# A change to a kernel

A Trainium2 kernel in Tile for eight cores. Each change is traced through the code before it is run; then its result is given, and at the end why.

## The inputs

From the reference program:

~~~python
D_MODEL = 1024
BATCH = 1
SEQ = 512
DEPTH = 1
CHUNK = 64
MEM_LEN = 256
HEAD_DIM = 64
SB_HEADS = 8
SB_WIDTH = SB_HEADS * HEAD_DIM
POOL_WINDOWS = (2, 4, 8, 16)
POOL_GROUPS = 4
POOL_GROUP_DIM = 64
POOL_WIDTH = POOL_GROUPS * POOL_GROUP_DIM
X_HEADS = 4
X_WIDTH = X_HEADS * HEAD_DIM
N_BRANCH = 3
IN_COLS = 3 * SB_WIDTH + POOL_WIDTH + X_WIDTH + N_BRANCH * D_MODEL
Q_BLOCK = 128
N_GROUPS = 4
EXPERTS_PER_GROUP = 4
N_EXPERTS = N_GROUPS * EXPERTS_PER_GROUP
TOP_K = 2
EXPERT_FF = 512
EPS = 1e-6
kernel_name = "stickbreak_pool_memxattn_hiermoe_trunk"
_drawn_inputs = setup_float32
def setup_float32(seed: int = 0) -> dict:
    key = jax.random.key(0)
    ks = jax.random.split(key, 24)
    f = jnp.float32
    L, D = DEPTH, D_MODEL
    def nrm(k, shape, fan_in):
        return jax.random.normal(k, shape, f) * (fan_in ** -0.5)
    def gain(k, shape):
        return 1.0 + 0.02 * jax.random.normal(k, shape, f)
    return {
        "x": jax.random.normal(ks[0], (BATCH, SEQ, D), f),
        "mem": jax.random.normal(ks[1], (BATCH, MEM_LEN, D), f),
        "norm_mix": gain(ks[2], (L, D)),
        "norm_mem": gain(ks[3], (L, D)),
        "w_in": nrm(ks[4], (L, D, IN_COLS), D),
        "w_pool": nrm(ks[5], (L, POOL_GROUPS, POOL_GROUP_DIM, POOL_GROUP_DIM), POOL_GROUP_DIM),
        "pool_scale": gain(ks[6], (L, POOL_WIDTH)),
        "w_kv_mem": nrm(ks[7], (L, D, 2 * X_WIDTH), D),
        "w_up_sb": nrm(ks[8], (L, SB_WIDTH, D), SB_WIDTH),
        "w_up_pool": nrm(ks[9], (L, POOL_WIDTH, D), POOL_WIDTH),
        "w_up_x": nrm(ks[10], (L, X_WIDTH, D), X_WIDTH),
        "w_out": nrm(ks[11], (L, D, D), D),
        "norm_ffn": gain(ks[12], (L, D)),
        "w_group": nrm(ks[13], (L, D, N_GROUPS), D),
        "b_group": 0.01 * jax.random.normal(ks[14], (L, N_GROUPS), f),
        "w_router": nrm(ks[15], (L, D, N_EXPERTS), D),
        "b_router": 0.01 * jax.random.normal(ks[16], (L, N_EXPERTS), f),
        "w_gate": nrm(ks[17], (L, N_EXPERTS, D, EXPERT_FF), D),
        "w_up": nrm(ks[18], (L, N_EXPERTS, D, EXPERT_FF), D),
        "w_down": nrm(ks[19], (L, N_EXPERTS, EXPERT_FF, D), EXPERT_FF),
        "norm_final": gain(ks[20], (D,)),
    }
def setup_float32(seed=0):
    import zlib
    import numpy as np
    out = dict(_drawn_inputs(seed))
    spreads = {}
    factors = {'norm_mix': 2.848,
     'norm_mem': 8.0,
     'pool_scale': 11.289,
     'b_group': 35.248,
     'b_router': 52.688,
     'norm_final': 8.689,
     'norm_ffn': 8.0}
    for name, (base, spread) in spreads.items():
        noise = np.random.default_rng([zlib.crc32(name.encode()), seed]).standard_normal(out[name].shape)
        drawn = base * np.exp(spread * noise) if base else spread * noise
        out[name] = __import__('jax').numpy.asarray(drawn.astype(out[name].dtype))
    for name, factor in factors.items():
        out[name] = (out[name] * factor).astype(out[name].dtype)
    return out
def setup_inputs():
    return {k: jnp.asarray(v).astype(jnp.bfloat16) for k, v in setup_float32(0).items()}
~~~

## The kernel

This version passes the check below. Parts that the changes do not touch are left out, as marked.

~~~python
import numpy as np
import ml_dtypes
import concourse.bass as bass
from concourse import mybir
from concourse.libnrt import PhysicalAddress, get_dma_mask_from_physical, logical_to_physical_core_id
F16 = mybir.dt.float16
BF = mybir.dt.bfloat16
F32 = mybir.dt.float32
AF = mybir.ActivationFunctionType
OP = mybir.AluOpType
AX = mybir.AxisListType
ET = mybir.EngineType
EPS = 1e-6
D = 1024
CAP = 128
def input_shard_spec():
    e = (None, ("core_a", "core_b", "hbm"), None, None)
    return {"w_gate": e, "w_up": e, "w_down": e}
def _consts(nc):
    i = np.arange(128)
    eye = np.eye(128, dtype=np.float32)
    tri = (i[:, None] >= i[None, :]).astype(np.float32)
    strict = (i[:, None] < i[None, :]).astype(np.float32)
    j = i % 64
    before = ((i[:, None] < j[None, :]) & (i[:, None] < 64)).astype(np.float32)
    iota1 = np.broadcast_to(i[None, :] + 1, (128, 128)).astype(np.float32)
    halves = (j[:, None] == j[None, :]).astype(np.float32)
    cbf = np.concatenate([eye, before, np.ones((128, 128)), iota1], 1).astype(ml_dtypes.bfloat16)
    c16 = np.concatenate([-tri, -np.ones((128, 128)), strict, eye, (strict - 1) * 60000], 1).astype(np.float16)
    c32 = np.concatenate([eye, halves], 1).astype(np.float32)
    band = np.zeros((8, 128, 304), np.float16)
    t, q = np.arange(128)[:, None], np.arange(144)[None, :]
    for c in range(8):
        w = 2 << (c // 2)
        inside = (q - t >= 0) & (q - t < w)
        own = (q == t).astype(np.float64)
        band[c, :, :144] = inside / w - own
        first = inside / np.minimum(q + 1.0, w) - own
        hi = first.astype(np.float16)
        band[c, :, 144:288] = hi
        band[c, :, 288:304] = (first - hi.astype(np.float64))[:, :16]
    return (nc.inline_tensor(cbf, "c_bf"), nc.inline_tensor(c16, "c_16"),
            nc.inline_tensor(c32, "c_32"), nc.inline_tensor(band, "c_band"))
def peer(arm, src, dst):
    a, b = (logical_to_physical_core_id(arm.logical - arm.logical % 8 + r, arm.node_id_4) for r in (src, dst))
    to = PhysicalAddress.from_phys(b, node_id=arm.node_id_4)
    return to, get_dma_mask_from_physical(a, b)
def kernel(tc, ins, outs):
    nc = tc.nc
    x, mem, out = ins["x"][0], ins["mem"][0], outs[0][0]
    w_in = ins["w_in"][0]
    pe, act, dve, pool, sp = nc.tensor, nc.scalar, nc.vector, nc.gpsimd, nc.sync
    d_bf, d_16, d_32, d_band = _consts(nc)
    with tc.sbuf_pool(name="sb", bufs=1) as sb, tc.sbuf_pool(name="wk", bufs=3) as wk, \
            tc.psum_pool(name="ps", bufs=8) as pp:
        def T(shape, dt, name, **kw):
            return sb.tile(shape, dt, name=name, **kw)
        def W(shape, dt, name, **kw):
            return wk.tile(shape, dt, name=name, tag=kw.pop("tag", name), **kw)
        def P(name, shape=(128, 512), dt=F32):
            return pp.tile(list(shape), dt, name=name, tag="bank")
        LNEXP = "natural_log_exp_and_others"
        act.preload_act_table_set(LNEXP)
        kp = "(k p) c -> p k c"
        pid = sp.partition_id()
# ... lines 66 to 75 left out
        act.dma_start(out=c16[:], in_=d_16[:, :])
        ident, before, onesb, iota1 = (cbf[:, k * 128:(k + 1) * 128] for k in range(4))
        ntri, nones, strict, ident16, negm = (c16[:, k * 128:(k + 1) * 128] for k in range(5))
        identf, halves = c32[:, 0:128], c32[:, 128:256]
        wqk = T([128, 8, 2, 64], BF, "wqk")
        wvu = T([128, 8, 96], BF, "wvu")
        wqx = T([128, 8, 64], BF, "wqx")
        wg = T([128, 8, 384], BF, "wg")
        for s in range(2):
            sp.dma_start(out=wqk[:, :, s, :], in_=w_in[:, bass.ds(pid * 64 + s * 512, 64)].rearrange(kp, p=128))
        sp.dma_start(out=wvu[:, :, 0:64], in_=w_in[:, bass.ds(pid * 64 + 1024, 64)].rearrange(kp, p=128))
        sp.dma_start(out=wvu[:, :, 64:96], in_=w_in[:, bass.ds(pid * 32 + 1536, 32)].rearrange(kp, p=128))
# ... lines 88 to 105 left out
        sp.dma_start(out=wpool[:], in_=ins["w_pool"][0].rearrange("g (s p) o -> p (g s) o", p=32))
        wsb = T([128, 4, D], BF, "wsb")
        wxm = T([128, 2, D], BF, "wxm")
        w_sb = ins["w_up_sb"][0].rearrange(kp, p=128)
        sp.dma_start(out=wsb[:, 0:2, :], in_=w_sb[:, 0:2, :])
        sp.dma_start(out=rows[32:40, :], in_=ins["norm_ffn"][0].rearrange("(k p) -> k p", p=128))
        sp.dma_start(out=wsb[:, 2:4, :], in_=w_sb[:, 2:4, :])
        sp.dma_start(out=rows[40:42, :], in_=ins["pool_scale"][0].rearrange("(k p) -> k p", p=128))
        sp.dma_start(out=wxm[:], in_=ins["w_up_x"][0].rearrange(kp, p=128))
        wo = T([128, 8, D], BF, "wo")
        wo_v = ins["w_out"][0].rearrange(kp, p=128)
        xres = T([128, 512], BF, "xres")
# ... lines 118 to 122 left out
        eu = T([128, 2, 8, 512], BF, "eu")
        ed = T([128, 2, 4, D], BF, "ed")
        def half_row(tile, src, h):
            return tile[64 * h:64 * h + 64, :], src[512 * h:512 * h + 512].partition_broadcast(64)
        small = [(c32[:], d_32[:, :]), (cbf[:, 128:512], d_bf[:, 128:512])]
        small += [(xres[64 * h:64 * h + 64, :], x[bass.ds(pid * 64, 64), 512 * h:512 * h + 512]) for h in range(2)]
# ... lines 129 to 132 left out
        for n in range(4):
            sp.dma_start(out=wo[:, 2 * n:2 * n + 2, :], in_=wo_v[:, 2 * n:2 * n + 2, :])
            sp.dma_start(out=small[2 * n][0], in_=small[2 * n][1])
            sp.dma_start(out=small[2 * n + 1][0], in_=small[2 * n + 1][1])
        for o, i in small[8:10]:
            sp.dma_start(out=o, in_=i)
        def load_up(e, t, w, after=None):
            for s in range(2):
                ks = slice(4 * s, 4 * s + 4)
                held(sp.dma_start(out=t[:, e, ks], in_=ins[w][0, e].rearrange(kp, p=128)[:, ks]), after)
        def load_down(e, after=None):
            for s in range(2):
                ks = slice(2 * s, 2 * s + 2)
                held(sp.dma_start(out=ed[:, e, ks], in_=ins["w_down"][0, e].rearrange(kp, p=128)[:, ks]), after)
        def held(dma, after):
            if after is not None:
                tc.add_manual_dep(dma.ins, after.ins.name,
                                  mybir.DependencyInfo(mybir.DependencyClass.Sync, mybir.DependencyReason.DATA),
                                  reason="leave the DMA rings to the exchange")
        load_up(0, eg, "w_gate")
        epsc = T([128, 1], F32, "epsc")
# ... lines 154 to 159 left out
        dve.memset(onesf[:], 1.0)
        def warm(n, m=128):
            wp = P("wp", (128, 512))
            for _ in range(n):
                pe.matmul(wp[0:m, :], lhsT=zz[:, 0:m], rhs=zz[:], start=True, stop=True)
        gc = T([128, 32], F32, "gc")
        gcq = T([128, 8, 2], F32, "gcq")
        def column_gains(row, n, lo):
            gps = P("gps", (128, 32), BF)
            pe.transpose(gps[:, 0:n], rows[row:row + n, :], ident[row:row + n, row:row + n])
            dve.tensor_copy(gc[:, lo:lo + n], gps[:, 0:n])
        def gains(lo, sh):
            return gc[:, lo:lo + 8].unsqueeze(2).to_broadcast([128, 8, sh])
        d_all = T([32, 8, 2, 64], F16, "d_all")
        o_sb = T([128, 8, 64], F16, "o_sb")
        o_xa = T([128, 8, 64], F16, "o_xa")
        g_all = T([128, 8, 3, 64], F32, "g_all")
        h_all = T([128, 8, 512], BF, "h_all")
        q_all = T([128, 8, 2], F32, "q_all")
        r_all = [T([128, 8, n], BF, f"r_all{u}") for u, n in enumerate((256, 128, 128))]
        f_all = h_all
        shared = [d_all, o_sb, o_xa, g_all, h_all, q_all] + r_all
        with tc.collective(replica_groups=[list(range(8))], shared_outs=[s[:] for s in shared], sems=13) as cc, \
                tc.manual_schedule(engines={ET.PE, ET.Activation, ET.DVE, ET.Pool, ET.SP}):
            sems = list(cc.sems)
            def exchange(dst, src, acquire, n=1, **kw):
                s = sems.pop(0)
                inc = 0
                if n == 1:
                    dst, src = [dst], [src]
                for a, b in zip(dst, src):
                    inc += cc.remote_dma_broadcast_einops(a, b, remote_sem=s, **kw)
                cc.wait_inc(s, inc, acquire=[acquire])
            class Norm:
                def __init__(self, tiles, nm):
                    n = len(tiles)
                    self.tiles, self.n, self.nm = tiles, n, nm
                    self.T = T([128, 8, n * 128], BF, f"T_{nm}")
                    self.ssq = T([128, n], F32, f"ssq_{nm}")
                    self.rst = T([128, n], F32, f"rst_{nm}")
                    self.rr = T([128, n * 128], F32, f"rr_{nm}")
                def transpose(self, t):
                    tp = P("tp", (128, 8, 128), BF)
                    for k in range(8):
                        pe.transpose(tp[:, k, :], self.tiles[t][:, k * 128:(k + 1) * 128], ident)
                    dve.tensor_copy(self.T[:, :, t * 128:(t + 1) * 128], tp[:])
                def square(self, t):
                    junk = W([128, D], BF, "junk", tag="f")
                    act.activation(junk[:], self.tiles[t][:], AF.Square, accum_out=self.ssq[:, t:t + 1])
                def rstd(self):
                    act.activation(self.rst[:], self.ssq[:], AF.Ln, scale=1.0 / D, bias=epsc[:])
                    act.activation(self.rst[:], self.rst[:], AF.Exp, scale=-0.5)
                def spread(self):
                    n = self.n
                    rp = P(f"rp_{self.nm}", (128, n * 128))
                    dg = W([128, n, 128], F32, "dg", tag="f")
                    dve.tensor_tensor(dg[:], ident.unsqueeze(1).to_broadcast([128, n, 128]),
                                      self.rst[:].unsqueeze(2).to_broadcast([128, n, 128]), OP.mult)
                    pe.matmul(rp[:], lhsT=onesf[:], rhs=dg[:].rearrange("p n c -> p (n c)"), start=True, stop=True)
                    self.rp = rp
            X, M = Norm(xs, "x"), Norm(ms, "m")
# ... lines 221 to 241 left out
            pool.tensor_tensor(wvu16[:, :, 96:128], wu32[:], wvu16[:, :, 64:96], OP.subtract)
            def split(w, g, nm):
                w32 = T([128, 8, 64], F32, "w32" + nm, tag="x1" if g else "pT")
                w2 = T([128, 8, 128], F16, nm)
                pool.tensor_tensor(w32[:], w[:], gains(g, 64), OP.mult)
                pool.tensor_copy(w2[:, :, 0:64], w32[:])
                pool.tensor_tensor(w2[:, :, 64:128], w32[:], w2[:, :, 0:64], OP.subtract)
                return w2
# ... lines 250 to 262 left out
            vup = P("vup", (128, 4, 128))
            def project_vu(ts):
                for t in ts:
                    for k in range(8):
                        pe.matmul(vup[:, t, :], lhsT=xT[:, k, t * 128:(t + 1) * 128], rhs=wvu16[:, k, :],
                                  start=(k == 0), stop=(k == 7))
# ... lines 269 to 290 left out
            wg16 = T([128, 8, 384], F16, "wg16")
            def scale_gates(ks):
                for k in ks:
                    dve.tensor_scalar(wg16[:, k, :], wg[:, k, :], gc[:, k:k + 1], None, OP.mult)
            def gate_logits(s):
                gp = P("gp")
                for k in range(8):
                    pe.matmul(gp[:], lhsT=wg16[:, k, 128 * s:128 * s + 128], rhs=xT[:, k, :], start=(k == 0), stop=(k == 7))
                return gp
            def gate_scale(s, gp):
                dve.tensor_tensor(gt[:, s].rearrange("p s t -> p (s t)"), gp[:], rr[:], OP.mult)
            def gate_tanh(s):
                gs_ = gt[:, s].rearrange("p s t -> p (s t)")
                act.activation(gs_, gs_, AF.Tanh, scale=0.5)
# ... lines 305 to 347 left out
            dve.tensor_tensor(kn[:], kxp[:], rrm[:], OP.mult)
            act.copy(kx1[0:64, :], kn[0:64, :])
            act.copy(kx1[64:128, :], kn[0:64, :])
            dve.tensor_tensor(qn[:], qxp[:], rr[:], OP.mult)
            act.copy(qx1[:], qn[:])
            pool.tensor_copy(kx2[0:64, :], kx1[0:64, :])
            pool.tensor_copy(qx2[64:128, :], qx1[0:64, :])
            dve.tensor_tensor(kt[64:128, :], kn[0:64, :], kx1[0:64, :], OP.subtract)
            dve.tensor_tensor(kx2[64:128, :], kt[64:128, :], kn[64:128, :], OP.add)
            dve.tensor_tensor(v16[:], vup[:, :, 0:64], rstb, OP.mult)
            dve.tensor_tensor(un[:], vup[:, :, 64:128], rstb, OP.mult)
            dve.tensor_tensor(vx[:], vxp[:], rstm[:].unsqueeze(2).to_broadcast([128, 2, 32]), OP.mult)
            dve.tensor_tensor(qx2[0:64, :], qn[0:64, :], qx1[0:64, :], OP.subtract)
            pool.tensor_tensor(u32[:], un[:, :, 0:32], un[:, :, 32:64], OP.add)
            pool.tensor_copy(uh[:], u32[:])
            pool.tensor_tensor(ul[:], u32[:], uh[:], OP.subtract)
            for jb in range(4):
                n = 512 - 128 * jb
                cp = zps[jb]
                pe.matmul(cp[:, :128], lhsT=ident16, rhs=negm, start=False, stop=False, skip_group_check=True)
                pe.matmul(cp[:, :n], lhsT=ntri, rhs=sps[jb][:], start=False, stop=(jb == 3), skip_group_check=True)
                for kb in range(jb + 1, 4):
                    pe.matmul(cp[:, (kb - jb) * 128:n], lhsT=nones, rhs=sps[kb][:], start=False, stop=(kb == 3),
                              skip_group_check=True)
                a = T([128, n], F16, f"a{jb}")
                act.activation(a[:], cp[:, :n], AF.Exp)
                aa.append(a)
            gate_scale(0, gp0)
            nmx = T([128, 4], F32, "nmx")
            sme = T([128, 4], F32, "sme")
            scp, p16s = [], []
            for t2 in range(2):
                sp_ = P("scp", (128, 2, 256))
                for u in range(2):
                    sl = slice((2 * t2 + u) * 128, (2 * t2 + u + 1) * 128)
                    pe.matmul(sp_[:, u, :], lhsT=qx1[:, sl], rhs=kx1[:], start=True, stop=False)
                    pe.matmul(sp_[:, u, :], lhsT=qx2[:, sl], rhs=kx2[:], start=False, stop=True)
                n2 = nmx[:, 2 * t2:2 * t2 + 2]
                dve.tensor_reduce(n2, sp_[:], AX.X, OP.max, negate=True)
                dve.tensor_scalar(n2, n2, 0.125, None, OP.mult)
                scp.append(sp_)
            avp = P("avp")
            for jb in range(4):
                pe.matmul(avp[0:64, jb * 128:], lhsT=v16[:, jb, :], rhs=aa[jb][:], start=(jb == 0), stop=(jb == 3))
            act.copy(osb[:], avp[0:64, :].rearrange("p (s t) -> p s t", t=64))
            exchange(o_sb[0:64], osb[:], o_sb[0:64], rearrange="R p S t -> S p R t")
            for t in range(4):
                p32 = W([128, 256], F32, "p32", tag="p32", bufs=2)
                p16 = W([128, 256], F16, "p16", bufs=4)
                act.activation(p32[:], scp[t // 2][:, t % 2, :], AF.Exp, scale=0.125, bias=nmx[:, t:t + 1], accum_out=sme[:, t:t + 1])
                dve.reciprocal(sme[:, t:t + 1], sme[:, t:t + 1])
                dve.tensor_scalar(p16[:], p32[:], sme[:, t:t + 1], None, OP.mult)
                p16s.append(p16)
            gate_tanh(0)
            gp1 = gate_logits(1)
            dp = P("dp")
            first = True
            for src in (uh, ul):
                for t in range(4):
                    n = min(144, 512 - 128 * t)
                    b = band[:, 144:144 + n] if t == 0 else band[:, 0:n]
                    pe.matmul(dp[0:32, t * 128:t * 128 + n], lhsT=src[:, t, :], rhs=b, start=first, stop=False,
                              skip_group_check=True)
                    first = False
            pe.matmul(dp[0:32, 0:16], lhsT=uh[:, 0, :], rhs=band[:, 288:304], start=False, stop=True, skip_group_check=True)
            d2 = T([32, 8, 2, 64], F16, "d2")
            dpv = dp[0:32, :].rearrange("p (s t) -> p s t", t=64)
            act.copy(d2[:, :, 0, :], dpv)
            dve.tensor_tensor(d2[:, :, 1, :], dpv, d2[:, :, 0, :], OP.subtract)
            exchange(d_all[:], d2[:], d_all[:], rearrange="R p S l t -> S p R l t")
            gate_scale(1, gp1)
            gate_tanh(1)
            exchange(g_all[:, :, 0:2], gt[:, 0:2], g_all[:, :, 0:2], rearrange="R p b S t -> S p R b t")
            ptp = [P("ptp", (128, 512), F16) for _ in range(2)]
            for t in range(4):
                for m in range(2):
                    pe.transpose(ptp[m][:, t * 128:(t + 1) * 128], p16s[t][:, m * 128:(m + 1) * 128], ident16)
            pT = T([128, 2, 512], F16, "pT")
            act.copy(pT[:, 0, :], ptp[0][:])
            dve.tensor_copy(pT[:, 1, :], ptp[1][:])
            gp2 = gate_logits(2)
# ... lines 429 to 433 left out
            dve.tensor_copy(oxa[:], xap[0:32, :].rearrange("p (s t) -> p s t", t=64))
            exchange(g_all[:, :, 2], gt[:, 2], g_all[:, :, 2], rearrange="R p S t -> S p R t")
            exchange(o_xa[0:32], oxa[:], o_xa[0:32], rearrange="R p S t -> S p R t")
            act.preload_act_table_set(LNEXP)
            column_gains(32, 10, 16)
            gwr = T([128, 8, 20], F32, "gwr")
# ... lines 440 to 451 left out
            for k in range(2):
                dve.tensor_scalar(pl32[:, k, :], plp[:, k, :], gc[:, 24 + k:25 + k], None, OP.mult)
            dve.tensor_copy(plh[:], pl32[:])
            dve.tensor_tensor(pll[:], pl32[:], plh[:], OP.subtract)
            upl = P("upl", (128, 8, 64))
            for m in range(8):
# ... lines 458 to 462 left out
            x1p = P("x1p")
            pe.matmul(x1p[:], lhsT=ident, rhs=xres[:], start=True, stop=False, skip_group_check=True)
            usb = P("usb", (128, 8, 64))
            ux = P("ux", (128, 8, 64))
# ... lines 467 to 471 left out
            dve.tensor_copy(o_sb[64:128, 0:8:2, :], o_sb[0:64, 1:8:2, :])
            act.copy(o_xa[32:64, 0:8:4, :], o_xa[0:32, 1:8:4, :])
            pool.tensor_copy(o_xa[64:96, 0:8:4, :], o_xa[0:32, 2:8:4, :])
            dve.tensor_copy(o_xa[96:128, 0:8:4, :], o_xa[0:32, 3:8:4, :])
            dve.scalar_tensor_tensor(t1[:], gv[:, 8:16], 1.0, upl[:], OP.add, OP.mult)
            for mm in range(2):
                msl = slice(4 * mm, 4 * mm + 4)
                for w, n, o, src in ((wsb, 4, usb, o_sb), (wxm, 2, ux, o_xa)):
                    for m in range(4 * mm, 4 * mm + 4):
                        for r in range(n):
                            pe.matmul(o[:, m, :], lhsT=w[:, r, m * 128:(m + 1) * 128], rhs=src[:, r * (8 // n), :],
                                      start=(r == 0), stop=(r == n - 1))
                dve.scalar_tensor_tensor(t0[:, msl], gv[:, 4 * mm:4 * mm + 4], 1.0, usb[:, msl], OP.add, OP.mult)
                dve.tensor_tensor(t0[:, msl], t0[:, msl], t1[:, msl], OP.add)
                last_gate = dve.scalar_tensor_tensor(t2_[:, msl], gv[:, 16 + 4 * mm:20 + 4 * mm], 1.0, ux[:, msl], OP.add, OP.mult)
                dve.tensor_tensor(t0[:, msl], t0[:, msl], t2_[:, msl], OP.add)
                act.activation(mh[:, msl], t0[:, msl], AF.Copy, scale=0.5)
                if mm == 0:
                    load_up(0, eu, "w_up", last_gate)
                    load_up(1, eg, "w_gate", last_gate)
            for k in range(8):
                for h in range(2):
                    pe.matmul(x1p[64 * h:64 * h + 64, :], lhsT=mh[:, k, :], rhs=wo[:, k, 512 * h:512 * h + 512],
                              start=False, stop=(k == 7), skip_group_check=True)
            x1 = T([128, 512], F32, "x1")
            def row_rstd(src, nm):
                junk = W([128, 512], F32, "junkf", tag="f")
                sq = T([128, 1], F32, f"sq_{nm}")
                act.activation(junk[:], src, AF.Square, accum_out=sq[:])
                return sq
            def rstd_of(sq, nm):
                sqp = P(f"sqp_{nm}", (128, 1))
                pe.matmul(sqp[:], lhsT=halves, rhs=sq[:], start=True, stop=True)
                r = T([128, 1], F32, f"r_{nm}")
                act.activation(r[:], sqp[:], AF.Ln, scale=1.0 / D, bias=epsc[:])
                act.activation(r[:], r[:], AF.Exp, scale=-0.5)
                return r
            sq1 = row_rstd(x1p[:], "1")
            dve.tensor_copy(x1[:], x1p[:])
            xtp = P("xtp")
            for j in range(4):
                pe.transpose(xtp[:, j * 128:(j + 1) * 128], x1[:, j * 128:(j + 1) * 128], identf)
            x1T = T([128, 4, 2, 64], F32, "x1T", tag="xs3")
            r1 = rstd_of(sq1, "1")
            dve.tensor_copy(x1T[:].rearrange("p j h t -> p (j h t)"), xtp[:])
            h2 = T([128, 512], BF, "h2", tag="qx1")
            dve.scalar_tensor_tensor(h2[:], x1[:], r1[:], g2b[:], OP.mult, OP.mult)
            exchange(h_all[:], h2[:], h_all[:], repeat="R p f -> S p R f")
            lgp = P("lgp", (64, 20))
            for j in range(4):
                for h in range(2):
                    pe.matmul(lgp[:], lhsT=x1T[:, j, h, :], rhs=gwr[:, 4 * h + j, :], start=(j + h == 0), stop=(j + h == 4))
            lg = T([64, 20], F32, "lg")
            dve.scalar_tensor_tensor(lg[:], lgp[:], r1[0:64, :], brow[:], OP.mult, OP.add)
            gmx = T([64, 1], F32, "gmx")
            ngm = T([64, 1], F32, "ngm")
            dve.tensor_reduce(gmx[:], lg[:, 0:4], AX.X, OP.max)
            ng = T([64, 4], F32, "ng")
            dve.tensor_scalar(ng[:], lg[:, 0:4], gmx[:], -1e30, OP.is_lt, OP.mult)
            elm = T([64, 4, 4], F32, "elm")
            dve.tensor_tensor(elm[:], lg[:, 4:20].rearrange("p (g e) -> p g e", g=4), ng[:].unsqueeze(2).to_broadcast([64, 4, 4]), OP.add)
            elf = elm[:].rearrange("p g e -> p (g e)")
            dve.tensor_scalar(ngm[:], gmx[:], -1.0, None, OP.mult)
            gex = T([64, 4], F32, "gex")
            gsm = T([64, 1], F32, "gsm")
            act.activation(gex[:], lg[:, 0:4], AF.Exp, bias=ngm[:], accum_out=gsm[:])
            top = T([64, 8], F32, "top")
            dve.max(top[:], elf)
            nv1 = T([64, 1], F32, "nv1")
            dve.tensor_scalar(nv1[:], top[:, 0:1], -1.0, None, OP.mult)
            dve.reciprocal(gsm[:], gsm[:])
            pr = T([64, 16], F32, "pr")
            act.activation(pr[:], elf, AF.Exp, bias=nv1[:])
            pm = T([64, 16], F32, "pm")
            psm = T([64, 1], F32, "psm")
            dve.scalar_tensor_tensor(pm[:], elf, top[:, 1:2], pr[:], OP.is_ge, OP.mult, accum_out=psm[:])
            gate = T([64, 8, 2], F32, "gate")
            dve.reciprocal(psm[:], psm[:])
            dve.tensor_scalar(gate[:].rearrange("p s e -> p (s e)"), pm[:], psm[:], gsm[:], OP.mult, OP.mult)
            mp = P("mp")
            pe.matmul(mp[:], lhsT=identf, rhs=x1[:], start=True, stop=False, skip_group_check=True)
            warm(3)
            exchange([q_all[0:64], q_all[64:128]], [gate[:], gate[:]], q_all[:], n=2, rearrange="R p S e -> S p R e")
            mb = T([128, 8, 2], BF, "mb")
            slots = dve.tensor_scalar(mb[:], q_all[:], 0.0, None, OP.is_gt)
            load_up(1, eu, "w_up", slots)
            load_down(0)
            load_down(1)
            for o, i in small[10:]:
                sp.dma_start(out=o, in_=i)
            rkp = P("rkp", (128, 8, 2))
            pe.matmul(rkp[:].rearrange("p r e -> p (r e)"), lhsT=before[0:64, :], rhs=mb[0:64].rearrange("p r e -> p (r e)"),
                      start=True, stop=False, skip_group_check=True)
            for r in range(7):
                pe.matmul(rkp[:, r + 1:8, :], lhsT=onesb[0:64, :], rhs=mb[0:64, r:r + 1, :].to_broadcast([64, 7 - r, 2]),
                          start=False, stop=(r == 6), skip_group_check=True)
            rk = T([128, 8, 2], BF, "rk")
            dve.scalar_tensor_tensor(rk[:], rkp[:], 1.0, mb[:], OP.add, OP.mult)
            S = T([128, 8, 2, CAP], BF, "S", tag="wg16")
            for r in range(0, 8, 2):
                dve.tensor_tensor(S[:, r:r + 2], rk[:, r:r + 2].unsqueeze(3).to_broadcast([128, 2, 2, CAP]),
                                  iota1.unsqueeze(1).unsqueeze(1).to_broadcast([128, 2, 2, CAP]), OP.is_equal)
            q16 = T([64, 8, 2], F16, "q16")
            dve.tensor_copy(q16[:], q_all[0:64])
            xt = T([128, 8, 2 * CAP], BF, "xt", tag="T_m")
            xp = [[P(f"xp{jp}{h}", (128, 2, 256)) for h in range(2)] for jp in range(2)]
            for r in range(8):
                for j in range(4):
                    for h in range(2):
                        sl = slice(64 * h, 64 * h + 64)
                        gather = pe.matmul(xp[j // 2][h][:, j % 2, :], lhsT=h_all[sl, r, j * 128:(j + 1) * 128],
                                  rhs=S[sl, r].rearrange("p e c -> p (e c)"), start=(r == 0 and j % 2 == 0), stop=(r == 7),
                                  skip_group_check=True)
            for jp in range(2):
                act.copy(xt[:, 2 * jp:2 * jp + 2, :], xp[jp][0][:])
                dve.tensor_copy(xt[:, 4 + 2 * jp:6 + 2 * jp, :], xp[jp][1][:])
            act.preload_act_table_set("silu_and_others")
            stp = P("stp", (128, 2, 8, 64), BF)
            gsp = P("gsp", (128, 2))
            for e in range(2):
                for r in range(8):
                    pe.transpose(stp[:, e, r, :], S[0:64, r, e, :], ident[0:64, 0:64])
                    pe.matmul(gsp[:, e:e + 1], lhsT=S[0:64, r, e, :], rhs=q16[:, r, e:e + 1], start=(r == 0), stop=(r == 7))
            gs = T([128, 2], F32, "gs")
            dve.tensor_copy(gs[:], gsp[:])
            ST = T([128, 2, 8, 64], BF, "ST", tag="wqk")
            stcopy = lambda: act.copy(ST[:, 0], stp[:, 0])
            stcopy1 = lambda: dve.tensor_copy(ST[:, 1], stp[:, 1])
            ats = []
            for e in range(2):
                ap_, up_ = P("ap_", (128, 4, CAP)), P("up_", (128, 4, CAP))
                for w, o in ((eg, ap_), (eu, up_)):
                    for f in range(4):
                        for k in (0, 1, 4, 5, 2, 3, 6, 7):
                            pe.matmul(o[:, f, :], lhsT=w[:, e, k, f * 128:(f + 1) * 128], rhs=xt[:, k, e * CAP:(e + 1) * CAP],
                                      start=(k == 0), stop=(k == 7))
                sg = W([128, 4, CAP], F32, "sg", tag="f")
                aT = T([128, 4, CAP], BF, f"aT{e}", tag=("kn", "kt")[e])
                act.activation(sg[:], ap_[:], AF.Silu)
                dve.tensor_tensor(aT[:], sg[:], up_[:], OP.mult)
                ats.append(aT)
                (stcopy1 if e else stcopy)()
            act.preload_act_table_set(LNEXP)
            ys = []
            for e in range(2):
                y = T([128, D], BF, f"y{e}", tag=f"m{e}")
                for h in range(2):
                    yep = P("yep")
                    for f in range(4):
                        pe.matmul(yep[:], lhsT=ats[e][:, f, :], rhs=ed[:, e, f, 512 * h:512 * h + 512], start=(f == 0), stop=(f == 3))
                    if h:
                        act.activation(y[:, 512 * h:512 * h + 512], yep[:], AF.Copy, scale=gs[:, e:e + 1])
                    else:
                        dve.tensor_scalar(y[:, 512 * h:512 * h + 512], yep[:], gs[:, e:e + 1], None, OP.mult)
                ys.append(y)
            pieces = ((0, 256), (256, 128), (384, 128))
            for u, (c0, n) in enumerate(pieces):
                per = 512 // n
                snd = T([128, 8, n], BF, f"snd{u}", tag=("T_x", "wo", "wsb")[u])
                for g in range(8 // per):
                    op_ = P("op_", (128, per, n))
                    for q in range(per):
                        r = per * g + q
                        for e in range(2):
                            for h in range(2):
                                pe.matmul(op_[64 * h:64 * h + 64, q, :], lhsT=ST[:, e, r, :],
                                          rhs=ys[e][:, 512 * h + c0:512 * h + c0 + n],
                                          start=(e == 0), stop=(e == 1))
                    if g % 2:
                        act.copy(snd[:, per * g:per * g + per, :], op_[:])
                    else:
                        dve.tensor_copy(snd[:, per * g:per * g + per, :], op_[:])
                exchange(r_all[u][:], snd[:], r_all[u][:], rearrange="R p S f -> S p R f")
            for u, (c0, n) in enumerate(pieces):
                for r in range(8):
                    pe.matmul(mp[:, c0:c0 + n], lhsT=ident, rhs=r_all[u][:, r, :], start=False, stop=(r == 7),
                              skip_group_check=True)
            r2_ = rstd_of(row_rstd(mp[:], "2"), "2")
            fo = T([128, 512], BF, "fo", tag="qx2")
            dve.scalar_tensor_tensor(fo[:], mp[:], r2_[:], g3b[:], OP.mult, OP.mult)
            near, far0, far1 = sems.pop(0), sems.pop(0), sems.pop(0)
            lower, upper = slice(0, 64), slice(64, 128)
            for arm in tc.SwitchCoreId([ET.Pool], n=128):
                rank = arm.logical % 8
                if rank:
                    to, mask = peer(arm, rank, 0)
                    for sem, rows_ in ([(near, slice(0, 128))] if rank < 4 else [(far0, lower), (far1, upper)]):
                        cc.remote_dma(f_all[rows_, rank, :], fo[rows_, :], remote_sem=sem, pid=to.pnc, routing_id=to.rid,
                                      dma_engine_mask=mask)
                else:
                    for sem, rows_, ranks in ((near, slice(0, 128), (1, 2, 3)), (far0, lower, (4, 5, 6, 7)),
                                              (far1, upper, (4, 5, 6, 7))):
                        inc = sum(peer(arm, r, 0)[1].bit_count() for r in ranks)
                        cc.wait_inc(sem, inc, acquire=[f_all[rows_, ranks[0]:ranks[-1] + 1, :]])
            out_v = out.rearrange("(r t) f -> t r f", t=64)
            halves_ = ((lower, slice(0, 512)), (upper, slice(512, 1024)))
            for rows_, cs in halves_:
                sp.dma_start(out=out[0:64, cs], in_=fo[rows_, :])
            for r0, r1 in ((1, 4), (4, 8)):
                for rows_, cs in halves_:
                    sp.dma_start(out=out_v[:, r0:r1, cs], in_=f_all[rows_, r0:r1, :])
~~~

## The check

Each version is built for the chip and then run in the instruction-level simulator with its race detector on. The run must end, and the outputs must be finite and agree with the reference within bounds. A version can fail by a data race, a semaphore race, a deadlock, NaN or inf, wrong values, a read of memory that it has not written, or a refusal by the build. The simulator fills memory that was never written with NaN and refuses most reads of bytes that still belong to an earlier tile. Tile gives a tile its slot at its first write; tiles of one tag take their slots in the order in which the code first writes them, while other ready work may be reordered; a deadlock over slots is found when the kernel is built.

## Change 1, to the kernel above

~~~diff
--- before.py
+++ after.py
@@ -6,6 +6,7 @@
 F16 = mybir.dt.float16
 BF = mybir.dt.bfloat16
 F32 = mybir.dt.float32
+I32 = mybir.dt.int32
 AF = mybir.ActivationFunctionType
 OP = mybir.AluOpType
 AX = mybir.AxisListType
@@ -565,40 +566,47 @@
             for r in range(7):
                 pe.matmul(rkp[:, r + 1:8, :], lhsT=onesb[0:64, :], rhs=mb[0:64, r:r + 1, :].to_broadcast([64, 7 - r, 2]),
                           start=False, stop=(r == 6), skip_group_check=True)
-            rk = T([128, 8, 2], BF, "rk")
+            cntp = P("cntp", (128, 2))
+            for r in range(8):
+                pe.matmul(cntp[:], lhsT=onesb[0:64, :], rhs=mb[0:64, r, :], start=(r == 0), stop=(r == 7))
+            rk = T([128, 8, 2], F16, "rk")
             dve.scalar_tensor_tensor(rk[:], rkp[:], 1.0, mb[:], OP.add, OP.mult)
+            def one_hot(S, rk):
+                for r in range(0, 8, 2):
+                    dve.tensor_tensor(S[:, r:r + 2], rk[:, r:r + 2].unsqueeze(3).to_broadcast([128, 2, 2, CAP]),
+                                      iota1.unsqueeze(1).unsqueeze(1).to_broadcast([128, 2, 2, CAP]), OP.is_equal)
             S = T([128, 8, 2, CAP], BF, "S", tag="wg16")
-            for r in range(0, 8, 2):
-                dve.tensor_tensor(S[:, r:r + 2], rk[:, r:r + 2].unsqueeze(3).to_broadcast([128, 2, 2, CAP]),
-                                  iota1.unsqueeze(1).unsqueeze(1).to_broadcast([128, 2, 2, CAP]), OP.is_equal)
+            one_hot(S, rk)
             q16 = T([64, 8, 2], F16, "q16")
             dve.tensor_copy(q16[:], q_all[0:64])
-            xt = T([128, 8, 2 * CAP], BF, "xt", tag="T_m")
-            xp = [[P(f"xp{jp}{h}", (128, 2, 256)) for h in range(2)] for jp in range(2)]
-            for r in range(8):
-                for j in range(4):
-                    for h in range(2):
-                        sl = slice(64 * h, 64 * h + 64)
-                        gather = pe.matmul(xp[j // 2][h][:, j % 2, :], lhsT=h_all[sl, r, j * 128:(j + 1) * 128],
-                                  rhs=S[sl, r].rearrange("p e c -> p (e c)"), start=(r == 0 and j % 2 == 0), stop=(r == 7),
-                                  skip_group_check=True)
-            for jp in range(2):
-                act.copy(xt[:, 2 * jp:2 * jp + 2, :], xp[jp][0][:])
-                dve.tensor_copy(xt[:, 4 + 2 * jp:6 + 2 * jp, :], xp[jp][1][:])
-            act.preload_act_table_set("silu_and_others")
-            stp = P("stp", (128, 2, 8, 64), BF)
-            gsp = P("gsp", (128, 2))
-            for e in range(2):
+            most = T([128, 1], I32, "most")
+            dve.tensor_reduce(most[:], cntp[:], AX.X, OP.max)
+            def gather(S):
+                xt = T([128, 8, 2 * CAP], BF, "xt", tag="T_m")
+                xp = [[P(f"xp{jp}{h}", (128, 2, 256)) for h in range(2)] for jp in range(2)]
                 for r in range(8):
-                    pe.transpose(stp[:, e, r, :], S[0:64, r, e, :], ident[0:64, 0:64])
-                    pe.matmul(gsp[:, e:e + 1], lhsT=S[0:64, r, e, :], rhs=q16[:, r, e:e + 1], start=(r == 0), stop=(r == 7))
-            gs = T([128, 2], F32, "gs")
-            dve.tensor_copy(gs[:], gsp[:])
-            ST = T([128, 2, 8, 64], BF, "ST", tag="wqk")
-            stcopy = lambda: act.copy(ST[:, 0], stp[:, 0])
-            stcopy1 = lambda: dve.tensor_copy(ST[:, 1], stp[:, 1])
-            ats = []
-            for e in range(2):
+                    for j in range(4):
+                        for h in range(2):
+                            sl = slice(64 * h, 64 * h + 64)
+                            pe.matmul(xp[j // 2][h][:, j % 2, :], lhsT=h_all[sl, r, j * 128:(j + 1) * 128],
+                                      rhs=S[sl, r].rearrange("p e c -> p (e c)"), start=(r == 0 and j % 2 == 0), stop=(r == 7),
+                                      skip_group_check=True)
+                for jp in range(2):
+                    act.copy(xt[:, 2 * jp:2 * jp + 2, :], xp[jp][0][:])
+                    dve.tensor_copy(xt[:, 4 + 2 * jp:6 + 2 * jp, :], xp[jp][1][:])
+                return xt
+            def slot_gates(S, tag):
+                stp = P("stp", (128, 2, 8, 64), BF)
+                gsp = P("gsp", (128, 2))
+                for e in range(2):
+                    for r in range(8):
+                        pe.transpose(stp[:, e, r, :], S[0:64, r, e, :], ident[0:64, 0:64])
+                        pe.matmul(gsp[:, e:e + 1], lhsT=S[0:64, r, e, :], rhs=q16[:, r, e:e + 1], start=(r == 0), stop=(r == 7))
+                gs = T([128, 2], F32, "gs" + tag)
+                dve.tensor_copy(gs[:], gsp[:])
+                ST = T([128, 2, 8, 64], BF, "ST" + tag, tag=tag)
+                return stp, gs, ST
+            def expert_up(e, xt):
                 ap_, up_ = P("ap_", (128, 4, CAP)), P("up_", (128, 4, CAP))
                 for w, o in ((eg, ap_), (eu, up_)):
                     for f in range(4):
@@ -609,39 +617,75 @@
                 aT = T([128, 4, CAP], BF, f"aT{e}", tag=("kn", "kt")[e])
                 act.activation(sg[:], ap_[:], AF.Silu)
                 dve.tensor_tensor(aT[:], sg[:], up_[:], OP.mult)
-                ats.append(aT)
-                (stcopy1 if e else stcopy)()
-            act.preload_act_table_set(LNEXP)
-            ys = []
-            for e in range(2):
-                y = T([128, D], BF, f"y{e}", tag=f"m{e}")
+                return aT
+            def expert_down(e, aT, gs, tag):
+                y = T([128, D], BF, f"y{tag}", tag=tag)
                 for h in range(2):
                     yep = P("yep")
                     for f in range(4):
-                        pe.matmul(yep[:], lhsT=ats[e][:, f, :], rhs=ed[:, e, f, 512 * h:512 * h + 512], start=(f == 0), stop=(f == 3))
+                        pe.matmul(yep[:], lhsT=aT[:, f, :], rhs=ed[:, e, f, 512 * h:512 * h + 512], start=(f == 0), stop=(f == 3))
                     if h:
                         act.activation(y[:, 512 * h:512 * h + 512], yep[:], AF.Copy, scale=gs[:, e:e + 1])
                     else:
                         dve.tensor_scalar(y[:, 512 * h:512 * h + 512], yep[:], gs[:, e:e + 1], None, OP.mult)
-                ys.append(y)
+                return y
+            xt = gather(S)
+            act.preload_act_table_set("silu_and_others")
+            stp, gs, ST = slot_gates(S, "wqk")
+            ats = [expert_up(0, xt)]
+            act.copy(ST[:, 0], stp[:, 0])
+            ats.append(expert_up(1, xt))
+            dve.tensor_copy(ST[:, 1], stp[:, 1])
+            act.preload_act_table_set(LNEXP)
+            ys = [expert_down(e, ats[e], gs, f"m{e}") for e in range(2)]
+            def scatter(op_, ST, ys, q, r, c0, n):
+                for e in range(2):
+                    for h in range(2):
+                        pe.matmul(op_[64 * h:64 * h + 64, q, :], lhsT=ST[:, e, r, :],
+                                  rhs=ys[e][:, 512 * h + c0:512 * h + c0 + n], start=(e == 0), stop=(e == 1))
+            extra = T([128, 8, 512], F32, "extra", tag="wo")
+            def overflow(p):
+                rk2 = T([128, 8, 2], F16, "rk2")
+                dve.tensor_scalar(rk2[:], rk[:], float(CAP * p), None, OP.subtract)
+                S2 = T([128, 8, 2, CAP], BF, "S2", tag="wg16")
+                one_hot(S2, rk2)
+                xt2 = gather(S2)
+                stp2, gs2, ST2 = slot_gates(S2, "wqx2")
+                act.copy(ST2[:, 0], stp2[:, 0])
+                dve.tensor_copy(ST2[:, 1], stp2[:, 1])
+                at2 = [expert_up(e, xt2) for e in range(2)]
+                ys2 = [expert_down(e, at2[e], gs2, ("wkx2", "wqk16")[e]) for e in range(2)]
+                for r in range(8):
+                    op_ = P("op_", (128, 1, 512))
+                    scatter(op_, ST2, ys2, 0, r, 0, 512)
+                    if p == 1:
+                        dve.tensor_copy(extra[:, r, :], op_[:, 0, :])
+                    else:
+                        dve.tensor_tensor(extra[:, r, :], extra[:, r, :], op_[:, 0, :], OP.add)
+            many = nc.values_load(most[0:1, 0:1], engines=[ET.PE, ET.Activation, ET.DVE], min_val=0, max_val=512)
+            with tc.If(many > CAP, preferred_fallthrough_block=False):
+                overflow(1)
+                for p in range(2, 512 // CAP):
+                    with tc.If(many > CAP * p, preferred_fallthrough_block=False):
+                        overflow(p)
+                act.preload_act_table_set(LNEXP)
+            snd_all = T([128, 8, 512], BF, "snd", tag="T_x")
             pieces = ((0, 256), (256, 128), (384, 128))
+            many_v = nc.values_load(most[0:1, 0:1], engines=[ET.DVE], min_val=0, max_val=512)
             for u, (c0, n) in enumerate(pieces):
                 per = 512 // n
-                snd = T([128, 8, n], BF, f"snd{u}", tag=("T_x", "wo", "wsb")[u])
+                snd = snd_all[:].rearrange("p r f -> p (r f)")[:, 8 * c0:8 * (c0 + n)].rearrange("p (r f) -> p r f", f=n)
                 for g in range(8 // per):
                     op_ = P("op_", (128, per, n))
                     for q in range(per):
-                        r = per * g + q
-                        for e in range(2):
-                            for h in range(2):
-                                pe.matmul(op_[64 * h:64 * h + 64, q, :], lhsT=ST[:, e, r, :],
-                                          rhs=ys[e][:, 512 * h + c0:512 * h + c0 + n],
-                                          start=(e == 0), stop=(e == 1))
+                        scatter(op_, ST, ys, q, per * g + q, c0, n)
                     if g % 2:
                         act.copy(snd[:, per * g:per * g + per, :], op_[:])
                     else:
                         dve.tensor_copy(snd[:, per * g:per * g + per, :], op_[:])
-                exchange(r_all[u][:], snd[:], r_all[u][:], rearrange="R p S f -> S p R f")
+                with tc.If(many_v > CAP, preferred_fallthrough_block=False):
+                    dve.tensor_tensor(snd, snd, extra[:, :, c0:c0 + n], OP.add)
+                exchange(r_all[u][:], snd, r_all[u][:], rearrange="R p S f -> S p R f")
             for u, (c0, n) in enumerate(pieces):
                 for r in range(8):
                     pe.matmul(mp[:, c0:c0 + n], lhsT=ident, rhs=r_all[u][:, r, :], start=False, stop=(r == 7),
~~~

### Trace

1. The diff, in order.
   - The alias `I32`.
   - New PSUM tile `cntp` (128,2) F32, tag "bank", with eight matmuls.
   - `rk` changes from BF to F16, still [128,8,2].
   - `one_hot` wraps the four DVE compares that fill `S`.
   - New `most` [128,1] I32, reduced on DVE from `cntp`.
   - `gather`, `slot_gates`, `expert_up`, `expert_down` and `scatter` wrap existing blocks. ST is tagged "wqk" as before; y is tagged m0 and m1 as before.
   - New `extra` [128,8,512] F32, tag "wo".
   - `overflow(p)` adds rk2, S2 (wg16), xt2 (T_m), ST2 (wqx2), aT (kn, kt) and ys2 (wkx2, wqk16).
   - `nc.values_load` runs on PE, Activation and DVE, followed by nested `tc.If`. A second load runs on DVE, with one small If per piece.
   - `snd_all` [128,8,512] BF, tag T_x, replaces three snd tiles in T_x, wo and wsb.

2. Count. `pe.matmul(cntp[:], lhsT=onesb[0:64, :], rhs=mb[0:64, r, :], start=(r == 0), stop=(r == 7))`: K=64, M=128, N=2. `onesb` is cbf columns 256 to 383, all ones. r=0 clears and overwrites, r=3 adds, r=7 closes. Every partition ends with the token count of each of the two experts over 8*64 = 512 tokens, so the maximum is at most 512 and fits `max_val=512`. `mb` is written by `slots` before this. Does the start flag hurt `rkp`? `cntp` is a separate tile of one padded bank, and the clear covers only its own bank, as the Trainium skill's page on PSUM states. Closed.

3. `most`. `dve.tensor_reduce(most[:], cntp[:], AX.X, OP.max)` reads one PSUM tensor and writes a 4-byte integer to SBUF along the free axis. Counts up to 512 are exact in fp32. Is it low-precision accumulation? A maximum adds nothing and its source is fp32. Whether the builder objects to an integer output of a reduction cannot be read from the code; nothing printed forbids it. Some risk remains.

4. `rk` as F16. The values are 0 or rank+1 up to 512. F16 holds integers exactly to 2048, where BF stopped at 256. The compare with `iota1` (BF, 1 to 128, exact) converts both inputs to fp32. Rank 1 hits column 0, rank 128 hits column 127, rank 129 hits none, and 0 hits none. S keeps the old content for ranks up to 128. Closed.

5. Main path against the old order.
   - gather, silu preload, slot_gates, expert_up(0), ACT copy of ST[:,0], expert_up(1), DVE copy of ST[:,1], LNEXP preload, expert_down: the same sequence as `ats.append(aT)` and `(stcopy1 if e else stcopy)()` gave.
   - Banks before the experts: mp, four xp, stp and gsp make seven. The xp banks end with the xt copies and gsp ends with gs, so mp, stp and the two pairs ap_/up_ make six of eight.
   - `cntp` is released by the `most` reduction, which stands on DVE before the xt copies and needs only matmuls that precede gather on PE. There is no slot cycle.

6. Is any name lost? The old variable `gather` held a matmul; no printed line reads it later, and the name is now the function. `stcopy` and `stcopy1` have no other printed use. `gs`, `ST`, `ys` and `ats` are assigned before `scatter(op_, ST, ys, q, per * g + q, c0, n)`. Closed.

7. `snd`. Tag T_x previously held `T_x` = 8*512*2 = 8192 bytes; `snd_all` is also 8192.
   - u=0: columns 0 to 2048, viewed as 8x256. u=1: 2048 to 3072, 8x128. u=2: 3072 to 4096, 8x128. These are disjoint and cover the tile exactly.
   - With u=0, per=2, g=0..3 fills rows 0..7 through slices of two. With u=1, per=4, g=0,1.
   - `exchange(..., snd, ...)` gets an access pattern where `snd[:]` gave one before, and wraps it in a list.
   - Could the DVE or ACT write of piece 1 race with the broadcast still reading piece 0? The byte ranges never meet. The last printed xT readers are the gate logits, long before. Closed.

8. `extra`: 8*512*4 = 16384 bytes, equal to wo's 8*1024*2. It is first written in `overflow(1)` by `dve.tensor_copy(extra[:, r, :], op_[:, 0, :])` for r=0..7, the whole tile. The `w_out` matmuls into x1p have finished well before. Could it be read without being written? The reader is guarded by `many_v > CAP`, the writer by `many > CAP`. Both registers come from `most[0:1, 0:1]`, which nothing rewrites between. If the count is at most 128 neither runs; if above, the write precedes the read on DVE and Tile orders the pair. Closed.

9. The body of the If. All its instructions are PE, ACT or DVE, matching the engines of `many`; there is no DMA, Pool work or collective inside. The later Ifs contain one DVE add, matching `many_v`.
   - `dve.tensor_scalar(rk2[:], rk[:], float(CAP * p), None, OP.subtract)`: with p=1, rank 129 becomes 1, rank 256 becomes 128, and 0 becomes -128 and matches nothing. p=2 and p=3 cover 257 to 384 and 385 to 512. Negative integers to -384 are exact in F16.
   - S2 takes wg16 after S's last use in `slot_gates`. xt2 takes T_m after `expert_up(1, xt)`. The at2 tiles take kn and kt after the first `expert_down`.
   - ST2 and y2 are 2048 bytes each. The names wqx2 and wkx2 are probably from `split`, whose tiles are also 8*128*2 = 2048 bytes; the calls, and the tile wqk16, are in left-out lines. At worst this would be 6 KiB of new tags, and the total cannot be formed.
   - ST and ys, read after the If, sit in wqk, m0 and m1, which the body leaves alone.

10. PSUM across the branch. `mp` opened its group with start=True and stays live; the body uses other banks. The body holds mp plus four xp, stp and gsp; then ap_/up_, yep and op_ follow as those close. `op_` (128,1,512) F32 is exactly one bank. The two h halves write partitions 0..63 and 64..127, separate quadrants, so h=1's start does not clear h=0's bits. Closed.

11. Waits. Do the exchange's Pool reads of `snd` miss the conditional add? The add precedes `exchange` in trace order and touches the same bytes, so a dependency is recorded; Tile schedules the If as a unit and generates the waits. Register loads of `most` follow its DVE write through a tracked read. No collective is skipped on one core only: the exchanges stand outside every If, so cores with different counts still send the same numbers of increments. `sems` pops are unchanged in number.

12. Activation tables. The main path enters the branch with LNEXP and leaves with it if not taken. If taken, Silu needs its set with no preload in the body; the Trainium skill's ScalarE page says a compiler pass normally places a load before each activation that needs one. The body ends with `act.preload_act_table_set(LNEXP)`. Ln and Exp in `rstd_of` follow with LNEXP on either path.

13. Is the branch taken on these inputs? The version before the change dropped ranks above 128 and agreed with the reference, which points to counts within 128, though the margin is not printed. If it is taken, step 9 shows the added experts' values are the missing terms, so correctness does not depend on it.

14. Weighing. No certain fault appears. The riskiest new access is the conditional read of `extra`, closed by both guards using the same `most`. The remaining doubts are builder treatment of the integer reduction and of Ifs under `manual_schedule`, where `SwitchCoreId` already branches on Pool alone. The forecast is a pass.

Verdict before the run: it passes the check (chance of passing: 68 in 100).

### Result

The version deadlocked.

~~~text
concourse.bass_interp.DeadlockException: Deadlock detected!
Tile xp00_1194 (needed by I-1185, BassTileConditionalBlock from kernel.py::666) is waiting for a slot of tag 'bank' of pool 'ps' (bufs=8); only 1 of that tag's slots is held (by mp_844), but this control-flow block can't start until as many are free as its body uses.
If the tiles on a line above must be live at the same time, raise bufs= for their tag or give some of them another tag.
Core 0, ins I-2190, InstTensorLoad from kernel.py::674 deadlocked waiting for instruction I-1185, BassTileConditionalBlock from kernel.py::666 to start in instruction I-2190
Core 0, ins I-2193, InstRegisterAlu from kernel.py::674 deadlocked waiting for instruction I-2190, InstTensorLoad from kernel.py::674 to start in instruction I-2193
Core 0, ins I-2195, InstRegisterAlu from kernel.py::674 deadlocked waiting for instruction I-2190, InstTensorLoad from kernel.py::674 to start in instruction I-2195
Core 0, ins I-2200, InstMatmult from kernel.py::644 deadlocked waiting for instruction I-1848, InstMatmult from kernel.py::644 to start in instruction I-2200
Core 0, ins I-2200, InstMatmult from kernel.py::644 deadlocked 
~~~

## Trying a fix

The message says the outer If, kernel.py::666, cannot start: xp00 lacks a 'bank' slot, one of 8 is held, by mp, and the block wants its body's whole count free first. Seven are free, so the body's count is eight. The body writes four xp, stp, gsp, two ap_/up_ pairs, four yep and eight op_ per overflow call, enough to fill the pool. mp opens with start=True before the branch and is last read by the final normalisation after it, so it never yields. The load at 674 and the matmul at 644 merely wait behind the block; the message is cut there. The change's large If set this off; step 10 counted live banks only. While it takes one of the eight 'bank' slots, mp must not live across the branch. Opening it afterwards serves both nesting levels without shrinking the pool.

~~~diff
--- before.py
+++ after.py
@@ -550,6 +550,4 @@
             dve.reciprocal(psm[:], psm[:])
             dve.tensor_scalar(gate[:].rearrange("p s e -> p (s e)"), pm[:], psm[:], gsm[:], OP.mult, OP.mult)
-            mp = P("mp")
-            pe.matmul(mp[:], lhsT=identf, rhs=x1[:], start=True, stop=False, skip_group_check=True)
             warm(3)
             exchange([q_all[0:64], q_all[64:128]], [gate[:], gate[:]], q_all[:], n=2, rearrange="R p S e -> S p R e")
@@ -670,4 +668,6 @@
                         overflow(p)
                 act.preload_act_table_set(LNEXP)
+            mp = P("mp")
+            pe.matmul(mp[:], lhsT=identf, rhs=x1[:], start=True, stop=False, skip_group_check=True)
             snd_all = T([128, 8, 512], BF, "snd", tag="T_x")
             pieces = ((0, 256), (256, 128), (384, 128))
~~~

Every bank tile written before the branch now has its last use before it, so all eight slots can come free; each nested If likewise follows the last uses of the outer body's banks. mp is still opened before its r_all matmuls, and x1 and identf keep their contents. No space is added. The remaining risk is a hidden fault in extra, first written inside the If and read outside, or in the SBUF tags and register loads. Chance of passing: 66 in 100.

The patched version passed the check.

The run confirms that opening `mp` behind the large If ends the deadlock, and that the build takes `extra`, the register loads and the integer reduction. The output does not show whether any count passed 128, so the pass alone does not show that the body of the If was ever executed or gives right values; the patched version was not run on a chip. The patch cures the fault for the check and keeps the whole change. It gives up issuing the `x1` matmul ahead of the expert work. `mp` could also open after the pieces loop, just before the adds of `r_all`.

## Why change 1 failed

The deciding rule is the one the build reports: where a control-flow block's tiles of a tag are all first written in its body, as those of 'bank' are here, it starts only when as many slots of that tag are free as its whole body uses. A tile written before the block and read after it takes one of those slots for the block's entire length, and its release waits for work behind the block. Before the change no such block stood between the opening of `mp` and its last read, so single tiles could take turns in the other seven slots.

On a chip. The build stops while the instructions are being ordered, so no program exists and nothing reaches a chip.

The trace in hindsight. Step 10 went wrong: "`mp` opened its group with start=True and stays live; the body uses other banks." It saw the tile that spans the branch, then let `ap_`/`up_`, `yep` and `op_` follow "as those close". It assumed that a block takes its slots one by one as straight-line code does, without testing what the block needs at its start.

The code printed `bufs=8`, 22 tiles of tag "bank" in one `overflow` call, which go round all eight slots, and `mp` written before and read after the If. Step 11 itself called the If a unit for scheduling, which gave the reason to ask. Step 5's count of seven, then six, was made for the main path only.

Step 13's question whether the branch is taken does not matter here, since the block is placed while ordering either way. Step 14 ranked the conditional read of `extra` as the riskiest access; the patched version keeps it and passes, though the output does not show whether that read was executed.

To carry over. When straight-line code is moved into a Tile If, list every tile of each tag that is live across the block and, where the body's tiles of that tag are all first written in it, check that the slots left over are as many as the body uses, not only the fewest that it could run in by taking turns; a PSUM accumulator opened early and read after the join takes one of them away.
